# A change to a kernel

A Trainium2 kernel in raw Bass. Each change is traced through the code before it is run; then its result is given, and at the end why.

## The inputs

From the reference program:

~~~python
D_MODEL = 1024
BATCH = 1
SEQ = 512
DEPTH = 2
CHUNK = 64
N_META = 16
Q_BLOCK = 128
HEAD_DIM = 64
DIFF_WIDTH = D_MODEL // 2
FOX_WIDTH = D_MODEL - DIFF_WIDTH
DIFF_HEADS = DIFF_WIDTH // (2 * HEAD_DIM)
FOX_HEADS = FOX_WIDTH // HEAD_DIM
ROT_DIM = HEAD_DIM // 4
ROPE_THETA = 500000.0
RMS_EPS = 1e-6
SUBLN_EPS = 1e-5
COL_SIZES = (DIFF_WIDTH, DIFF_WIDTH, DIFF_WIDTH, DIFF_WIDTH,
             FOX_WIDTH, FOX_WIDTH, FOX_WIDTH, FOX_HEADS, FOX_WIDTH)
D_IN = 4 * DIFF_WIDTH + 4 * FOX_WIDTH + FOX_HEADS
DEPTH_2 = 1
MEM_LEN = 256
NSA_HEADS = 8
NSA_KV_HEADS = 2
NSA_GROUP = NSA_HEADS // NSA_KV_HEADS
SB_HEADS = 8
MIX_WIDTH = (NSA_HEADS + SB_HEADS) * HEAD_DIM
CMP_LEN = 32
CMP_STRIDE = 16
CMP_HIDDEN = 256
SEL_BLOCK = 64
SEL_TOPK = 16
WINDOW = 512
ROT_DIM_2 = HEAD_DIM // 4
MEM_HEADS = 4
D_FF = 2816
NORM_EPS = 1e-6
NEG = -1e30
FORCE_SCORE = 1e4
KV_W = NSA_KV_HEADS * HEAD_DIM
IN_COLS = sum(IN_SPLITS)
_drawn_inputs = setup_inputs
def setup_inputs(seed=0):
    out = dict(first_inputs(seed))
    for name, value in second_inputs(seed + 1).items():
        if name != "x":
            out[name + "_2"] = value
    return out
def setup_inputs(seed=0):
    import zlib
    import numpy as np
    out = dict(_drawn_inputs(seed))
    spreads = {}
    factors = {'forget_bias': 3.593,
     'subln_gain': 5.716,
     'nsa_q_norm_2': 8.0,
     'nsa_kc_norm_2': 8.0,
     'nsa_ks_norm_2': 8.0,
     'nsa_kw_norm_2': 8.0,
     'cmp_pos_k_2': 8.0,
     'cmp_pos_v_2': 3.254,
     'mem_x_norm_2': 8.0,
     'mem_kv_norm_2': 8.0,
     'mem_q_norm_2': 8.0,
     'mem_k_norm_2': 8.0,
     'ffn2_norm_2': 3.24}
    for name, (base, spread) in spreads.items():
        noise = np.random.default_rng([zlib.crc32(name.encode()), seed]).standard_normal(out[name].shape)
        drawn = base * np.exp(spread * noise) if base else spread * noise
        out[name] = __import__('jax').numpy.asarray(drawn.astype(out[name].dtype))
    for name, factor in factors.items():
        out[name] = (out[name] * factor).astype(out[name].dtype)
    return out
~~~

## The kernel

This version passes the check below. Parts that the changes do not touch are left out, as marked.

~~~python
import math
from contextlib import ExitStack
import numpy as np
import concourse.bass as bass
from concourse import mybir
F32 = mybir.dt.float32
F32R = mybir.dt.float32r
I32 = mybir.dt.int32
ALU = mybir.AluOpType
ACT = mybir.ActivationFunctionType
AX = mybir.AxisListType
D = 1024
T = 512
M = 16
L = M + T
# ... lines 16 to 18 left out
CW = 1056
# ... lines 20 to 59 left out
PART = {key: i for i, key in enumerate(k for k, _, s in CHUNKS if s)}
# ... lines 61 to 90 left out
        self.sem, self.n, self.at = sem, 0, Values()
# ... lines 92 to 111 left out
    def wait_ge(self, sem, value):
        if value > self.seen.get(sem, 0):
            self.e.wait_ge(sem, value)
            self.seen[sem] = value
def program(nc, wstream, wpairs, xT, memT, pos, const, param, out):
# ... lines 117 to 120 left out
    with ctx:
# ... lines 122 to 125 left out
        def sb(name, shape, dt=F32, at=None):
            return (at or ctx).enter_context(nc.sbuf_tensor(name, shape, dt))
        tile, rows, sums, rot = signal("tile"), signal("rows"), signal("sums"), signal("rot")
        score, flip, pv, turn, one_mm = signal("score"), signal("flip"), signal("pv"), signal("turn"), signal("one_mm")
        w_hi, x_hi, sq, a_out = signal("w_hi"), signal("x_hi"), signal("sq"), signal("a_out")
        prob, a_flip, a_end, a_one = signal("prob"), signal("a_flip"), signal("a_end"), signal("a_one")
        acc, x_norm, v_lo, v_out, roped = signal("acc"), signal("x_norm"), signal("v_lo"), signal("v_out"), signal("roped")
        peak, v_flip, mixed, v_end, v_one = signal("peak"), signal("v_flip"), signal("mixed"), signal("v_end"), signal("v_one")
        w_lo, x_lo, p_meta, p_one = signal("w_lo"), signal("x_lo"), signal("p_meta"), signal("p_one")
        s_hi, s_lo, w_sum = signal("s_hi"), signal("s_lo"), signal("w_sum")
        every = [s_hi, s_lo, w_sum, tile, rows, sums, rot, score, flip, pv, turn, one_mm, w_hi, x_hi, sq, a_out, prob, a_flip, a_end,
                 a_one, acc, x_norm, v_lo, v_out, roped, peak, v_flip, mixed, v_end, v_one, w_lo, x_lo, p_meta, p_one]
# ... lines 138 to 155 left out
        wh = [sb(f"wh{i}", [128, CW], F32R) for i in range(2)]
        wl = [sb(f"wl{i}", [128, CW], F32R) for i in range(2)]
# ... lines 158 to 168 left out
        rst = sb("rst", [128, L])
        tmpn = sb("tmpn", [128, 2, L])
# ... lines 171 to 173 left out
        osb, fin = tmpn, xb
        PS = ctx.enter_context(nc.psum_tensor("ps", [128, 8 * 512], F32))
# ... lines 176 to 197 left out
        LF = sb("LF", [128, 3, 40], at=one)
        one.close()
        mid = ExitStack()
        cs = sb("cs", [128, 2, T], at=mid)
        cos2, sin2 = cs[:, 0, :], cs[:, 1, :]
# ... lines 203 to 210 stand in the diff
        KSW = sb("KSW", [128, 2, 2, 2, T], F32R, at=nsa)
        VSW = sb("VSW", [128, 4, 256], at=nsa)
        Gt = sb("Gt", [128, 4, 24], at=nsa)
        KC = sb("KC", [128, 2, 32], at=nsa)
        VC = sb("VC", [128, 8, 64], at=nsa)
# ... lines 216 to 225 left out
        SPb = sb("SPb", [128, 2, 4, T], at=two)
        Ab = sb("Ab", [128, 2, 4, T], at=two)
        RT = sb("RT", [128, 2, T], at=two)
        two.close()
# ... lines 230 to 270 left out
        for i, (key, _, whole) in enumerate(CHUNKS):
            slot_user[i] = (whole, key)
        pair_raw = raw + rawx + [HF[:, 4 * T:6 * T], HF[:, 6 * T:8 * T], xs[:, :, :].rearrange("p a b -> p (a b)")]
        pair_wh, pair_wl = wh + whx, wl + wlx
# ... lines 275 to 299 left out
        def early_room(st):
            return [tile["wout", 1, 7]] if st == "ffn1" else [v_out["mo", 7], v_lo["ffn1", "act", 21],
# ... lines 302 to 348 left out
        def split_hi(e, on, p):
            if p >= len(PARTS):
                return
            c = CHUNK[PARTS[p]]
            n = CHUNKS[c][1]
            on.wait_ge(d_raw[c % 2], 16 * (c // 2 + 1))
            if p >= 2:
                on.wait_ge(*tile[PARTS[p - 2]])
            for s in half_handed(p):
                on.wait_ge(*s)
            e.activation(wh[p % 2][:, 0:n], raw[c % 2][:, 0:n], ACT.Copy).then_inc(*w_hi(p))
        def split_lo(e, on, p):
            if p >= len(PARTS):
                return
            c = CHUNK[PARTS[p]]
            n = CHUNKS[c][1]
            on.wait_ge(*w_hi[p])
            e.tensor_tensor(wl[p % 2][:, 0:n], raw[c % 2][:, 0:n], wh[p % 2][:, 0:n].bitcast(F32),
                            ALU.subtract).then_inc(*w_lo(p))
# ... lines 368 to 371 left out
        def split_lo_dve(e, on, p):
            c = CHUNK[PARTS[p]]
            on.wait_ge(*w_hi[p])
            e.tensor_tensor(wl[p % 2][:, 0:1024], raw[c % 2][:, 0:1024], wh[p % 2][:, 0:1024].bitcast(F32),
                            ALU.subtract).then_inc(*s_lo(*PARTS[p]))
# ... lines 377 to 380 left out
        def early_tile(e, on, key, o, n, x_hi_of, x_lo_of, src, between=None):
# ... lines 382 to 397 left out
        def feature_tile(e, on, key, o, n, c0, x, src=None, nk=KT, col=None, last=True):
# ... lines 399 to 431 left out
        def norm_pe(e, on, st, n, halves, k0, a0, extra=None):
# ... lines 433 to 441 left out
        def norm_act_scale(e, on, st, n, halves, k0, last, r):
            o = split_cols(PS[:, 512 * k0:512 * (k0 + halves)], halves, n // halves)
            on.wait_ge(*sums[st, last, halves - 1])
            e.activation(three(r, halves), o, ACT.Ln, bias=1e-6).then_inc(*a_one(st, "ln"))
            on.wait_ge(*a_one[st, "ln"])
            e.activation(r, r, ACT.Exp, scale=-0.5).then_inc(*a_one(st, "scale"))
        def gained_hi(e, on, st, k, src, gain, dh, *ready):
            for s in ready:
                on.wait_ge(*s)
            e.activation(dh, src, ACT.Copy, scale=gain).then_inc(*x_hi(st, k))
        def gained_lo(e, on, st, k, src, gain, dh, dl):
            on.wait_ge(*x_hi[st, k])
            e.scalar_tensor_tensor(dl, src, gain, dh.bitcast(F32), ALU.mult, ALU.subtract).then_inc(*v_lo(st, k))
        def turned_scale_pe(e, on, st, firsts, r, of=(0, 2, 4, 6)):
# ... lines 456 to 465 left out
        bank, turns = {}, {}
        def pair(key, of=(0, 2, 4, 6)):
# ... lines 468 to 542 left out
        def token_pe(e, on, v, l, ncols, x, firsts, until, src=None, of=tuple(range(8))):
# ... lines 544 to 629 left out
        def last_values_act(e, on, l):
            for i in (1, 3):
                on.wait_ge(*token_done("vb0", l, i, 5))
                on.wait_ge(*v_one["rt", "n%d" % l])
                e.activation(VB[:, i, 0:256], token_out("vb0", l, i, 256), ACT.Copy, scale=rT[:, i:i + 1]).then_inc(
# ... lines 635 to 643 left out
        def proj_act(e, on, l):
# ... lines 645 to 658 left out
            for c in range(2):
                v = "va%d" % c
                split_hi(e, on, PART[v, l, 0] + 2)
                for i in (1, 3):
                    on.wait_ge(*token_done(v, l, i, 5))
                    on.wait_ge(*v_one["rt", st])
                    e.activation(VA[:, i, 256 * c:256 * c + 256], token_out(v, l, i, 256), ACT.Copy,
                                 scale=rT[:, i:i + 1]).then_inc(*a_out(v, l, i))
# ... lines 667 to 674 left out
            for c in range(8):
# ... lines 676 to 679 left out
                e.activation(G[:, c, c0:c0 + n], G[:, c, c0:c0 + n], ACT.Silu).then_inc(*a_out(*key))
                if c == 0:
                    on.wait_ge(*v_one["scan", l])
                    e.activation(NCh[0:8, :], Pb1[0:8, 1, :], ACT.Copy).then_inc(*a_one("nch", l))
            e.preload_act_table_set(LN_EXP)
        def proj_dve(e, on, l):
# ... lines 686 to 688 left out
            for j, (kind, c) in enumerate(FEATS):
# ... lines 690 to 714 left out
                if j == 3:
                    turned_scale_dve(e, on, st, 5, rT)
                    on.wait_ge(*x_hi[st, KT - 1])
                    on.wait_ge(*v_lo[st, KT - 1])
# ... lines 719 to 744 left out
            e.scalar_tensor_tensor(b_, z_, 0.0, a_, ALU.min, ALU.subtract).then_inc(*v_one("forget", l))
# ... lines 746 to 758 left out
            e.tensor_tensor_scan(ncm, onesr, PS[0:8, 512 * b + 112:512 * b + 640], 0.0, ALU.mult,
                                 ALU.subtract).then_inc(*v_one("scan", l))
            gate(1)
            on.wait_ge(*a_one["nch", l])
            e.tensor_tensor(NCh[32:40, :], ncm, NCh[0:8, :].bitcast(F32), ALU.subtract).then_inc(*v_one("ncl", l))
# ... lines 764 to 774 left out
        def lambda_dve(e, on):
            for l in range(2):
                b = 8 * l
                on.wait_ge(*a_one["lam", l])
                e.tensor_tensor(small[:, b + 4:b + 5], small[:, b + 3:b + 4], small[:, b + 2:b + 3],
                                ALU.subtract).then_inc(*v_one("lam", l, 2))
# ... lines 781 to 815 left out
        class Plan:
# ... lines 817 to 874 left out
            def bank(self, u):
                wide = len(self.items[u].blocks) > 4
                return self.flip_banks[0 if wide else self.number[u] % len(self.flip_banks)]
        def begin_pe(e, on, plan, s):
            for u in plan.begin.get(s, []):
# ... lines 880 to 885 left out
                r.then_inc(*score(plan.name, u))
        def attention_pe(e, on, plan):
# ... lines 888 to 890 left out
            for s in range(plan.steps):
# ... lines 892 to 902 left out
                for u in plan.flips.get(s - 1, []):
# ... lines 904 to 909 left out
                    if u == plan.jobs[0] and plan.layer is not None:
                        on.wait_ge(*v_out["vb0", plan.layer, 4])
                        on.wait_ge(*a_out["vb0", plan.layer, 3])
# ... lines 913 to 921 left out
        def attention_act(e, on, plan):
            units, name = plan.units, plan.name
            for s in range(plan.steps):
# ... lines 925 to 940 left out
                for u in plan.flips.get(s, []):
                    if not plan.on_dve[u]:
# ... lines 943 to 946 left out
                        e.activation(plan.PT[i % 2][:, 0:n], PS[:, lo:lo + n], ACT.Copy).then_inc(*a_flip(name, u))
                for key, k in plan.ends.get(s, []):
                    end_act(e, on, plan, key, k)
        def attention_dve(e, on, plan):
            units, name = plan.units, plan.name
            def maximum(u):
                x = units[u]
                lo = 512 * x.banks[0] + x.o0
                on.wait_ge(*score[name, u])
# ... lines 956 to 960 left out
            for s in range(plan.steps):
# ... lines 962 to 976 left out
                if 0 <= u < len(units) and units[u].pair:
                    q0, q, n = units[u - 1].total[0], units[u].total[0], units[u].n
                    p0, p1 = plan.slot(u - 1)[:, 0:n], plan.slot(u)[:, 0:n]
# ... lines 980 to 983 left out
                    e.scalar_tensor_tensor(q, q, neglam[units[u].group[1]], q0, ALU.mult, ALU.mult).then_inc(
                        *v_one("ratio", name, u))
                    on.wait_ge(*v_one.now())
                    e.scalar_tensor_tensor(p0, p1, q, p0, ALU.mult, ALU.add).then_inc(*mixed(name, u))
# ... lines 988 to 1074 left out
        def end_act(e, on, plan, key, k):
# ... lines 1076 to 1098 left out
            elif (key[0], k) in (("diff", 5), ("fox", 2), ("mem", 2), ("nsa1", 5)):
# ... lines 1100 to 1107 left out
                e.activation(dh[:, t0:t0 + ntile, c0:c0 + nq], ending(f, ntile, nq), ACT.Copy).then_inc(*x_hi("ao", *key))
        def end_dve(e, on, plan, key, k):
# ... lines 1110 to 1124 left out
            if kind == "diff":
# ... lines 1126 to 1128 left out
                q0 = small[:, 52:56]
# ... lines 1130 to 1133 left out
                elif k == 2 and i >= 0:
                    e.reciprocal(q0, rs[:, i % 2, 0:8:2]).then_inc(*v_end(*key, "q0"))
                    on.wait_ge(*v_end.now())
                    e.tensor_tensor(ms, ms, q0, ALU.mult).then_inc(*v_end(*key, "ms1"))
                    on.wait_ge(*v_end.now())
                    e.tensor_tensor(ms, ms, q0, ALU.mult).then_inc(*v_end(*key, "ms"))
                elif k == 3:
                    on.wait_ge(*a_end[key + ("rms",)])
                    if i >= 0:
                        e.tensor_tensor(ms, ms, q0, ALU.mult).then_inc(*v_end(*key, "scale"))
# ... lines 1144 to 1194 left out
        def end_low(e, on, key, signal_):
# ... lines 1196 to 1201 left out
            e.tensor_tensor(dl[:, t0:t0 + ntile, c0:c0 + nq], ending(f, ntile, nq),
                            dh[:, t0:t0 + ntile, c0:c0 + nq].bitcast(F32), ALU.subtract).then_inc(*signal_("ao", *key))
        MS = Pb1[:, 3, 272:528]
        def meta_pe(e, on, key, k):
            _, kind, l = key
            Q, K, V, nh, hd = (QA, KA, VA, 4, 128) if kind == "diff" else (QB, KB, VB, 8, 64)
            if k == 0:
# ... lines 1209 to 1217 left out
                r.then_inc(*one_mm("meta", kind, l, "score"))
# ... lines 1219 to 1237 left out
        def meta_dve(e, on, key, k):
# ... lines 1239 to 1244 left out
            if k == 1:
                on.wait_ge(*one_mm["meta", kind, l, "score"])
# ... lines 1247 to 1250 left out
                e.tensor_tensor(P3, three(ps, 8), mx.unsqueeze(2).to_broadcast([16, 8, 16]), ALU.subtract).then_inc(
# ... lines 1252 to 1325 left out
        def residual_pe(e, on, name, x, n, c0, put, src=None):
# ... lines 1327 to 1356 left out
        def wout_act(e, on, l):
            n, c0 = shape(l, "out")
            st = "n1" if l == 0 else "fin"
            for c in range(KT):
# ... lines 1361 to 1365 left out
                if l:
                    dst = xb[:, c % 2, 0:T] if c else scratch[:, 3, 0:T]
                    if c > 2:
                        on.wait_ge(*acc["gain", c - 2])
                    e.activation(dst, src, ACT.Square, scale=P_("g_final", c, c + 1)).then_inc(*sq("gain", c))
        def wout_dve(e, on, l):
            n, c0 = shape(l, "out")
            st = "n1" if l == 0 else "fin"
            for c in range(KT):
# ... lines 1375 to 1377 left out
                dst = three(h[:, c, c0:c0 + n], halves)
                e.tensor_tensor(dst, dst, out_of(key, n), ALU.add).then_inc(*v_out(*key))
# ... lines 1380 to 1388 left out
        def parts_pool(e, on, first, last):
            for q in range(PART[first], PART[last] + 1):
                split_lo(e, on, q + 2)
# ... lines 1392 to 1403 left out
        def final_dve(e, on):
# ... lines 1405 to 1407 left out
            e.tensor_tensor(r2, PS[:, 512 * bank["gain"]:512 * bank["gain"] + T], r, ALU.mult).then_inc(*v_one("r2", 0))
# ... lines 1409 to 1430 left out
        def mixed_high(e, on, st, i):
            on.wait_ge(*x_norm[(st,) + MADE[i]])
            e.activation(mixed_rows(XSh, i), MIXED[i], ACT.Copy).then_inc(*x_hi(st, "x", i))
        def mixed_dve(e, on, st):
            r, _ = token_scale(st)
            def low(i):
                on.wait_ge(*x_norm[(st,) + MADE[i]])
                on.wait_ge(*x_hi[st, "x", i])
                e.tensor_tensor(mixed_rows(XSl, i), MIXED[i], mixed_rows(XSh, i).bitcast(F32), ALU.subtract).then_inc(
# ... lines 1440 to 1445 left out
            def turn_(i):
# ... lines 1447 to 1453 left out
                elif i == 4:
                    on.wait_ge(*x_norm[st, "t", 3])
                    on.wait_ge(*v_lo[st, "x", 1])
# ... lines 1457 to 1472 left out
        def pair_high(e, on, st, q):
# ... lines 1474 to 1478 left out
            e.activation(pair_wh[half_at(st, q)][:, 0:1024], src[:, 0:1024], ACT.Copy).then_inc(*s_hi(st, u, i))
        def pair_low(e, on, st, q):
# ... lines 1481 to 1484 left out
            e.tensor_tensor(pair_wl[s][:, 0:1024], src[:, 0:1024], pair_wh[s][:, 0:1024].bitcast(F32),
                            ALU.subtract).then_inc(*s_lo(st, u, i))
        def pair_sum(e, on, st, u, name):
            of = {role: pair_raw[s][:, 0:1024] for role, s in HOME[u].items()}
            if name == "a":
# ... lines 1490 to 1493 left out
                dst, x, y = of["a"], of["21"], of["22"]
            elif name == "c":
                on.wait_ge(*pair_loaded(st, u, "11"))
                on.wait_ge(*w_sum[st, "a", u])
                dst, x, y = of["21"], of["21"], of["11"]
            elif name == "b":
# ... lines 1500 to 1502 left out
                dst, x, y = of["11"], of["11"], of["a"]
            else:
# ... lines 1505 to 1507 left out
                dst, x, y = of["12"], of["12"], of["11"]
            e.tensor_tensor(dst, x, y, ALU.add).then_inc(*w_sum(st, name, u))
        def pairs_pe(e, on, st):
            for q in range(7 * PAIRS):
# ... lines 1512 to 1515 left out
                on.wait_ge(*v_lo[st, "x", i])
# ... lines 1517 to 1525 left out
        def pair_gates(e, on, st, u):
# ... lines 1527 to 1532 left out
            e.activation(three(gates_, 4), three(ends, 4)[:, :, 0:256], ACT.Silu).then_inc(*a_out(st, "pair", u))
        def pairs_act(e, on, st):
# ... lines 1535 to 1537 left out
            for q in range(n):
                u, i = q // 7, q % 7
                if i == 1:
                    if u:
                        on.wait_ge(*v_out[st, "two", u - 1])
                    on.wait_ge(*tile[st, "pair", u, 0])
                    e.activation(alone, pair_out(u, 0), ACT.Copy).then_inc(*a_out(st, "first", u))
# ... lines 1545 to 1548 left out
            for f in range(2):
                split_hi(e, on, PART[st + "k", f])
                act_high(e, on, st, f)
            pair_gates(e, on, st, PAIRS - 1)
        def pairs_dve(e, on, st):
            def add(name, u, dst, i, other, sign, *ready):
# ... lines 1555 to 1557 left out
                if sign > 0:
                    r = e.tensor_tensor(dst, pair_out(u, i), other, ALU.add)
                else:
                    r = e.scalar_tensor_tensor(dst, pair_out(u, i), -1.0, other, ALU.mult, ALU.subtract)
                r.then_inc(*v_out(st, name, u))
            def products(u):
                f = PLAIN + 2 * u
                on.wait_ge(*a_out[st, "pair", u])
# ... lines 1566 to 1570 left out
            for q in range(n):
# ... lines 1572 to 1578 left out
                if i == 3:
                    ready = [v_out[st, "hidden", u - 1]] if u else []
                    add("end11", u, END["end11"], 2, alone, 1, a_out[st, "first", u], *ready)
                if i == 4:
                    add("two", u, second, 3, alone, 1, v_out[st, "end11", u])
                    add("five", u, fifth, 1, second, 1, v_out[st, "two", u])
# ... lines 1585 to 1604 left out
        def act_high(e, on, st, f):
            on.wait_ge(*(tile[st, "pair", PAIRS - 1, f // 2] if f < OUTER else tile[st + "k", f - OUTER]))
            on.wait_ge(*act_made(st, f))
            e.activation(act_at(XSh, f), hidden(f), ACT.Copy).then_inc(*x_hi(st, "act", f))
        def act_low(e, on, st, f):
            on.wait_ge(*x_hi[st, "act", f])
            on.wait_ge(*act_made(st, f))
            e.tensor_tensor(act_at(XSl, f), hidden(f), act_at(XSh, f).bitcast(F32), ALU.subtract).then_inc(
                *v_lo(st, "act", f))
# ... lines 1614 to 1617 left out
        def ffn_pe(e, on, st):
            if st == "ffn2":
                next_pair(6)
            for f in range(PLAIN):
                ps = claim(on, pair((st, f)), 2, v_out[st, "up", f])
                for s, part in enumerate(("g", "u")):
# ... lines 1624 to 1630 left out
            for f in range(FT):
                on.wait_ge(*x_hi[st, "act", f])
                on.wait_ge(*v_lo[st, "act", f])
                if f < OUTER:
# ... lines 1635 to 1637 left out
                    for m in range(KT):
                        if f == 0:
                            outs[m] = claim(on, down_bank(m), 1, v_out[st, "d", m])
                        r = mm3(e, outs[m], wh[p % 2][:, 128 * m:128 * m + 128], wl[p % 2][:, 128 * m:128 * m + 128],
                                act_at(XSh, f), act_at(XSl, f), f == 0, False)
                    r.then_inc(*tile(st + "k", f))
            for m in range(KT):
# ... lines 1645 to 1647 left out
                for f in range(OUTER, FT):
                    w0 = 128 * (f - OUTER)
                    r = mm3(e, outs[m], wh[p % 2][:, w0:w0 + 128], wl[p % 2][:, w0:w0 + 128], act_at(XSh, f),
                            act_at(XSl, f), False, f == FT - 1)
                r.then_inc(*tile(st + "d", m))
        def ffn_act(e, on, st):
            split_hi(e, on, PART[st + "g", 0] + 2)
            if st == "ffn1":
# ... lines 1656 to 1663 stand in the diff
                on.wait_ge(*v_out[st, "gate", f])
                e.activation(xb[:, f % 2, 0:T], xb[:, f % 2, 0:T], ACT.Silu).then_inc(*a_out(st, "silu", f))
                mixed = ((0, 1), (2, 3), (5, 6), ())[f]
                if f:
                    for i in mixed[:1]:
                        mixed_high(e, on, st, i)
                if 0 < f < PLAIN - 1:
                    split_hi(e, on, PART[st + "u", f] + 2)
                if f + 2 < PLAIN:
                    split_hi(e, on, PART[st + "g", f + 1] + 2)
# ... lines 1674 to 1678 left out
            for f in range(OUTER):
                for g in acts_due(f):
                    act_high(e, on, st, g)
                split_hi(e, on, PART[st + "k", f] + 2)
                if st == "ffn1" and f == OUTER - 2:
                    rotary_act(e, on)
            for m in range(KT):
                split_hi(e, on, PART[st + "d", m] + 2)
# ... lines 1687 to 1691 left out
        def ffn_dve(e, on, st):
# ... lines 1693 to 1695 left out
            def scaled_out(f):
                b = bank[st, f]
# ... lines 1698 to 1703 left out
                e.tensor_tensor(tmpn[:, f % 2, 0:T], PS[:, 512 * b + 512:512 * b + 1024], r, ALU.mult).then_inc(
                    *v_out(st, "up", f))
            def product(f):
                on.wait_ge(*v_out[st, "up", f])
                on.wait_ge(*a_out[st, "silu", f])
                e.tensor_tensor(hidden(f), xb[:, f % 2, 0:T], tmpn[:, f % 2, 0:T], ALU.mult).then_inc(
# ... lines 1710 to 1745 left out
            for f in range(OUTER):
                for g in acts_due(f):
                    act_low(e, on, st, g)
                if st == "ffn1":
                    if f < KT:
                        on.wait_ge(*sq["gain", f])
                        e.scalar_tensor_tensor(h[:, f, M:L], h[:, f, M:L], P_("g_final", f, f + 1), rst[:, 0:T],
# ... lines 1753 to 1767 left out
        def ffn_pool(e, on, st):
            split_lo(e, on, PART[st + "g", 1])
            split_lo(e, on, PART[st + "u", 1])
# ... lines 1771 to 1814 left out
        MIX = [("nq", 0), ("qs", 0), ("nq", 1), ("qs", 1), ("nq", 2), ("qs", 2), ("nq", 3), ("qs", 3), ("nk", 0), ("nk", 1)]
        NORMED = [x for x in MIX if x[0][0] == "n"]
        SWAPS = [(kind, l, c) for l in range(2) for kind in ("dq", "dk") for c in range(4)]
        def hooks(j):
            found = [("rope", MIX[j - 3])] if 3 <= j < 13 and MIX[j - 3] in NORMED else []
            return found + ([("norm", MIX[j - 1])] if 1 <= j < 11 and MIX[j - 1] in NORMED else [])
# ... lines 1821 to 1837 left out
        def head_out_dve(e, on, key, r):
# ... lines 1839 to 1841 left out
            e.tensor_tensor(x_, PS[:, 512 * bank[key]:512 * bank[key] + n], r, ALU.mult).then_inc(*v_out(*key))
# ... lines 1843 to 1853 left out
        def head_norm_act(e, on, key):
            n, _, s = head_cols(key)
            b = bank[("norm",) + key]
# ... lines 1857 to 1880 left out
        def head_rope_dve(e, on, key):
# ... lines 1882 to 1884 left out
            if i:
                on.wait_ge(*a_out[NORMED[i - 1] + ("high", 1)])
# ... lines 1887 to 1892 left out
            b = bank[("rope",) + key]
# ... lines 1894 to 1896 left out
        def head_low_dve(e, on, key):
            u = scratch[:, 0, 0:head_cols(key)[0]]
            for g, (p0, p1, highs, lows) in enumerate(highs_lows(key)):
                on.wait_ge(*a_out[key + ("high", g)])
                on.wait_ge(*roped[key + ("add",)])
                for j, dst in enumerate(lows):
                    r = e.tensor_tensor(dst, u[p0:p1, :], highs[0].bitcast(F32), ALU.subtract)
            r.then_inc(*roped(*key, "low"))
        def head_rope_act(e, on, key):
            n, _, _ = head_cols(key)
            on.wait_ge(*roped[key + ("add",)])
            for g, (p0, p1, highs, lows) in enumerate(highs_lows(key)):
                for dst in highs:
                    r = e.activation(dst, scratch[p0:p1, 0, 0:n], ACT.Copy)
                r.then_inc(*a_out(*key, "high", g))
# ... lines 1912 to 1917 left out
        def hooks_dve(e, on, j, between=None):
            for what, key in hooks(j):
                if what == "norm":
                    head_norm_dve(e, on, key)
                else:
                    head_rope_dve(e, on, key)
# ... lines 1924 to 1929 stand in the diff
            x = normed("mix")
            for s in range(2):
                claim(on, pair(("kc", s), SINGLES), 1, v_out["kc", s])
                feature_tile(e, on, ("kc", s), out_of(("kc", s), T), T, M, x)
                if s == 0:
                    norm_pe(e, on, "mix", T, 1, pair("mix", SINGLES), SUMMED("mix"))
                else:
                    turned_scale_pe(e, on, "mix", [128 * i for i in range(4)], rst, SINGLES)
            for j, key in enumerate(MIX):
# ... lines 1939 to 1943 left out
            for v in range(3):
                for half in token_pe(e, on, "nv", v, 264, x, starts2, lambda i: (a_out["nv", v, i],), of=TOKENS):
# ... lines 1946 to 1949 left out
            for c in range(4):
                key = ("ks", c)
                claim(on, pair(key, SINGLES), 1, v_out[key])
                feature_tile(e, on, key, out_of(key, T), T, M, x)
        def mix_act(e, on):
            p = PART["kc", 0]
            norm_act_scale(e, on, "mix", T, 1, bank["mix"], 0, rst[:, 0:T])
            split_hi(e, on, p + 2)
            split_hi(e, on, p + 3)
            for j, key in enumerate(MIX):
                split_hi(e, on, PART[key] + 2)
                hooks_act(e, on, j)
# ... lines 1962 to 1967 stand in the diff
                    e.preload_act_table_set(LN_EXP)
            def gates_out(v, i):
                ps = token_out("nv", v, i, 264)
                on.wait_ge(*token_done("nv", v, i, 4))
                if v:
                    on.wait_ge(*v_out["nv", v, i])
                else:
                    on.wait_ge(*v_one["rt"])
                    e.activation(VSW[:, i, :], ps[:, 0:256], ACT.Copy, scale=rT[:, i:i + 1])
                e.activation(Gt[:, i, 8 * v:8 * v + 8], ps[:, 256:264], ACT.Exp, scale=rTneg[:, i:i + 1]).then_inc(
                    *a_out("nv", v, i))
            for v in range(3):
                for half in range(2):
                    j = 10 + 2 * v + half
                    split_hi(e, on, PART["nv", v, half] + 2)
                    hooks_act(e, on, j)
                    if j in KEYS_AT:
                        keys_act(e, on, KEYS_AT.index(j))
                    if half == 0:
                        for i in range(3):
                            gates_out(v, i)
# ... lines 1989 to 2001 stand in the diff
            for s in range(2):
                src, r = PS[:, 512 * bank["kc", s]:512 * bank["kc", s] + T], rst[:, 0:T]
                on.wait_ge(*tile["kc", s])
                if s:
                    on.wait_ge(*v_one["y", 0])
                for g, (a, b) in enumerate(((0, 64), (64, 128))):
                    e.tensor_tensor(X2[0:64, g, :], src[a:b, :], r[a:b, :], ALU.mult)
                    w = e.tensor_tensor(X2[64:128, g, 0:T - 1], src[a:b, 1:T], r[a:b, 1:T], ALU.mult)
                w.then_inc(*v_out("kc", s))
# ... lines 2011 to 2020 left out
            e.tensor_scalar(rTneg[:, 0:4], rT[:, 0:4], -1.0, None, ALU.mult, ALU.bypass).then_inc(*v_one("rt"))
            for j, key in enumerate(MIX):
                r = rst[:, 0:T]
                if j == 9:
# ... lines 2025 to 2038 stand in the diff
                    e.tensor_copy(hid[:, s, :, :], PS[:, 512 * HELD:512 * HELD + 1024].rearrange(
                        "p (a b) -> p a b", a=2)[:, :, 0:64]).then_inc(*v_one("hid", s))
                if j < 9:
                    hooks_dve(e, on, j)
            def values_out(v, i):
                src = token_out("nv", v, i, 256).rearrange("p (a b d) -> p a b d", a=2, b=2)
                on.wait_ge(*token_done("nv", v, i, 4))
                on.wait_ge(*v_one["zeros"])
# ... lines 2047 to 2061 left out
                if v:
                    values_out(v, 3)
            on.wait_ge(*a_out["nv", 2, 3])
            e.tensor_scalar(Gt[:, :, :], Gt[:, :, :], 1.0, None, ALU.add, ALU.bypass).then_inc(*v_one("gates", 0))
            on.wait_ge(*v_one.now())
# ... lines 2067 to 2079 stand in the diff
                claim(on, HELD, 2, v_one["hid", s])
            c = CHUNK["w1", t]
            ww = raw[c % 2]
            on.wait_ge(d_raw[c % 2], 16 * (c // 2 + 1))
            on.wait_ge(*v_one["y", s])
# ... lines 2085 to 2114 left out
        def keys_act(e, on, k):
            ps = PS[:, 512 * HELD:512 * HELD + 64]
            if k == 0:
                on.wait_ge(*one_mm["keys", 0])
                e.activation(x_, ps, ACT.Copy).then_inc(*a_one("keys", 0))
# ... lines 2120 to 2126 left out
        def keys_dve(e, on, k):
            ce = small[:, 64:192].rearrange("p (c h n) -> p c h n", c=2, h=2)
            if k == 0:
# ... lines 2130 to 2138 left out
                on.wait_ge(*v_one["zeros"])
# ... lines 2140 to 2146 left out
            else:
# ... lines 2148 to 2150 left out
                on.wait_ge(*a_out["nk", 1, "high", 1])
# ... lines 2152 to 2159 left out
                for g, (a, b) in enumerate(((0, 64), (64, 128))):
                    for a_, b_ in ((0, 64), (64, 128)):
                        r = e.tensor_copy(KC[a_:b_, g, :], kcx[a:b, 64 + 32 * g:96 + 32 * g])
                r.then_inc(*v_one("kc"))
        ONE_BANK = 7
        def compressed_pe(e, on, i, k):
            c0 = 128 * i
            if k == 0:
                ps = claim(on, ONE_BANK, 1, v_one["cmp", i, "sub"])
                on.wait_ge(d_cst2, 16)
                on.wait_ge(*v_one["kc"])
# ... lines 2171 to 2175 left out
                r.then_inc(*one_mm("cmp", i, "score"))
# ... lines 2177 to 2189 left out
        def compressed_act(e, on, i, k):
# ... lines 2191 to 2194 left out
            elif k == 5:
                on.wait_ge(*one_mm["cmp", i, "flip"])
                e.activation(scratch[:, 1, 0:256], ps[:, 0:256], ACT.Copy).then_inc(*a_one("cmp", i, "flip"))
            elif k == 7:
# ... lines 2199 to 2201 left out
                e.activation(OA[:, i % 2, :], ps, ACT.Copy).then_inc(*a_one("cmp", i, "out"))
        def compressed_dve(e, on, i, k):
# ... lines 2204 to 2207 left out
            if k == 1:
                on.wait_ge(*one_mm["cmp", i, "score"])
                e.tensor_reduce(mx, S3, AX.X, ALU.max).then_inc(*v_one("cmp", i, "max"))
            elif k == 2:
                on.wait_ge(*v_one["cmp", i, "max"])
                e.tensor_tensor(P3, S3, mx.unsqueeze(2).to_broadcast([128, 8, 32]), ALU.subtract).then_inc(
# ... lines 2214 to 2262 left out
        def nsa_plan():
            units, begins = [], []
            for i in range(4):
# ... lines 2266 to 2268 left out
                for br in range(2):
                    key, c0, n = ("nsa%d" % br, i), 128 * i, 128 * (i + 1)
                    for m in range(8):
# ... lines 2272 to 2276 left out
                        units.append(Unit(
                            terms=terms, n=n, o0=0, banks=(u % 3, 1),
                            ready=[(a_out, ("nk", 1, "high", 1)), (roped, ("nk", 1, "low")), (v_one, ("gates", 1))],
# ... lines 2280 to 2284 left out
            return Plan("nsa", units, [Pb2], PT2, (3, 4), [(tile, ("ks", 3))], begins)
# ... lines 2286 to 2290 left out
            k = SB.index((a, j))
            return PS[:, 512 * sb_bank(k):512 * sb_bank(k) + T - 128 * j]
        def sb_pe(e, on):
            def begin(k):
# ... lines 2295 to 2302 stand in the diff
            begin(1)
            end_pe(e, on, plans["nsa"], *plans["nsa"].held)
            for k in range(len(SB) + 3):
                if 2 <= k < len(SB) + 2:
                    a, j = SB[k - 2]
                    u, q0 = a % 2, 128 * j
                    n, ps = T - q0, sb_psum(a, j)
                    on.wait_ge(*v_out["sb", "sp", a, j])
                    r = e.matmul(ps, C("tri"), SPb[:, u, j, 0:n], start=False, stop=True, skip_group_check=True)
                    if j < 3:
                        on.wait_ge(*v_out["sb", "rt", a, j + 1])
                        r = e.matmul(ps[:, 128:n], C("negone"), RT[:, u, q0 + 128:T], start=False, stop=True,
# ... lines 2315 to 2318 left out
                if k >= 3 and SB[k - 3][1] == 0:
                    a = SB[k - 3][0]
                    u, t_ = a % 2, a // 2
                    if u == 0:
                        claim(on, 6 + t_ % 2, 1, a_out["sb", "out", t_])
                    o = PS[:, 512 * (6 + t_ % 2):512 * (7 + t_ % 2)]
                    on.wait_ge(*prob["sb", a, 0])
                    for j in range(4):
                        vt = VSB[:, j, t_, 2 * u:2 * u + 2, :]
# ... lines 2328 to 2330 left out
        def sb_act(e, on):
            for k in range(len(SB) + 3):
                if k < len(SB):
# ... lines 2334 to 2336 left out
                    e.activation(e_, e_, ACT.Exp).then_inc(*a_out("sb", "exp", a, j))
                    on.wait_ge(*a_out["sb", "exp", a, j])
                    e.activation(e_, e_, ACT.Ln, bias=1.0).then_inc(*a_out("sb", "ln", a, j))
# ... lines 2340 to 2343 left out
                if k >= 3 and SB[k - 3][1] == 0 and SB[k - 3][0] % 2:
                    a = SB[k - 3][0]
                    t_ = a // 2
                    f, before = place(("sb", t_))
                    on.wait_ge(*pv["sb", a])
                    on.wait_ge(*ao_lo(before))
                    e.activation(fin[:, f, 0:T], PS[:, 512 * (6 + t_ % 2):512 * (7 + t_ % 2)], ACT.Copy).then_inc(
# ... lines 2351 to 2356 stand in the diff
                    a, j = SB[k]
                    u, n = a % 2, T - 128 * j
                    o = sb_psum(a, j)
                    on.wait_ge(*score["sb", a, j])
                    if k == 0:
# ... lines 2362 to 2367 left out
                if 1 <= k < len(SB) + 1:
# ... lines 2369 to 2371 left out
                    on.wait_ge(*a_out["sb", "ln", a, j])
                    if a >= 2:
                        on.wait_ge(*one_mm["suffix", a - 2, 0])
                    e.tensor_tensor(sp, Ab[:, u, j, 0:n], sb_psum(a, j), ALU.max).then_inc(*v_out("sb", "sp", a, j))
                if 2 <= k < len(SB) + 2:
                    a, j = SB[k - 2]
                    u, q0 = a % 2, 128 * j
                    n = T - q0
# ... lines 2380 to 2384 left out
                        e.tensor_copy(RT[:, u, 384:512], sp).then_inc(*v_out("sb", "rt", a, 3))
                    elif j:
                        on.wait_ge(*one_mm["suffix", a, j])
                        on.wait_ge(*v_out["sb", "rt", a, j + 1])
                        e.tensor_copy(RT[:, u, q0:q0 + 128], sp[:, 0:128])
                        e.tensor_tensor(RT[:, u, q0 + 128:T], RT[:, u, q0 + 128:T], sp[:, 128:n], ALU.add).then_inc(
                            *v_out("sb", "rt", a, j))
        def sb_pool(e, on):
            for t_ in range(4):
                f, _ = place(("sb", t_))
# ... lines 2395 to 2400 stand in the diff
            for c in residual_pe(e, on, ("wout2",), mix_ao, T, M, lambda key: pair(key, SINGLES)):
                if c == 6:
                    norm_pe(e, on, "memkv", 256, 1, pair("memkv", SINGLES), [(3, acc["mem", 7])])
            for c in range(2):
                claim(on, pair(("mk", c), SINGLES), 1, v_out["mk", c])
# ... lines 2406 to 2415 left out
            for half in token_pe(e, on, "mv", 0, 256, normed("memkv"), [0, 128], lambda i: (a_out["mv", 0, i],),
# ... lines 2417 to 2421 left out
            def mo_cols(m, a, b, group):
                p, w = PART["mo", m // 4], 128 * (m % 4)
                hh, ll = wh[p % 2], wl[p % 2]
# ... lines 2425 to 2428 left out
                o = PS[:, 512 * bank["mo", m] + a:512 * bank["mo", m] + b]
# ... lines 2430 to 2445 left out
        def memory_act(e, on):
            for c in range(KT):
                split_hi(e, on, PART["wout2", c] + 2)
                gained_hi(e, on, "memx", c, h[:, c, M:L], P_("g_memx", c, c + 1), xmh[:, c, :], v_out["wout2", c])
                square(e, on, "memx", c, h[:, c, M:L], [v_out["wout2", c]], slot_free("memx", c, {0: [], 1: [], 2: []}))
                for k in (2 * c - 2, 2 * c - 1) if 1 <= c < 5 else ():
# ... lines 2452 to 2454 left out
                    dst = scratch[:, 3, 256:512] if k else scratch[:, 3, 0:256]
                    e.activation(dst, hm[:, k, :], ACT.Square).then_inc(*sq("mem", k))
                if c == 6:
                    norm_act_scale(e, on, "memkv", 256, 1, bank["memkv"], 0, rstm[:, :])
            for c in range(2):
                split_hi(e, on, PART["mk", c] + 2)
                head_square_act(e, on, ("mk", c), [sums["memkv", 0, 0]])
            norm_act_scale(e, on, "memx", T, 1, bank["memx"], 0, rst[:, 0:T])
            split_hi(e, on, PART["mq", 0] + 2)
# ... lines 2464 to 2466 left out
            split_hi(e, on, PART["mq", 1] + 2)
            head_norm_act(e, on, ("mq", 0))
            head_square_act(e, on, ("mq", 1), [sums["memx", 0, 0]])
            split_hi(e, on, PART["mv", 0, 0] + 2)
            head_norm_act(e, on, ("mq", 1))
            for i in range(2):
                on.wait_ge(*token_done("mv", 0, i, 2))
                on.wait_ge(*v_one["rt", "memkv"])
                e.activation(VM[:, i, :], token_out("mv", 0, i, 256), ACT.Copy, scale=rTm[:, i:i + 1]).then_inc(
                    *a_out("mv", 0, i))
            split_hi(e, on, PART["mv", 0, 1] + 2)
            attention_act(e, on, plans["mem"])
            for half in range(2):
                for m in range(4 * half, 4 * half + 4):
                    if m == 3:
                        split_hi(e, on, PART["mo", 0] + 2)
                    gained_hi(e, on, "ffn2", m, h[:, m, M:L], P_("g_ffn2", m, m + 1), xh[:, m, M:L], v_out["mo", m])
                    square(e, on, "ffn2", m, h[:, m, M:L], [], slot_free("ffn2", m, {0: [], 1: [], 2: []}))
            split_hi(e, on, PART["mo", 1] + 2)
        def memory_dve(e, on):
            on.wait_ge(*pv["sb", 7])
            e.memset(QM[:, :, :], 0.0).then_inc(*v_one("qm"))
            for c in range(KT):
                key = ("wout2", c)
                on.wait_ge(*tile[key])
                e.tensor_tensor(h[:, c, M:L], h[:, c, M:L], PS[:, 512 * bank[key]:512 * bank[key] + T], ALU.add).then_inc(
# ... lines 2493 to 2558 left out
        for t_ in range(4):
# ... lines 2560 to 2577 left out
        def scalar(e, on):
# ... lines 2579 to 2588 left out
            e.activation(maskR[:, :], xb[:, 0, 128:328], ACT.Copy).then_inc(*a_one("ident"))
# ... lines 2590 to 2599 left out
        def vector(e, on):
            e.memset(tmpn[:, 0, 0:128], 0.0).then_inc(*v_one("warm"))
# ... lines 2602 to 2652 left out
        def sync(e, on):
# ... lines 2654 to 2674 left out
            on.wait_ge(*a_out["sb", "out", 3])
# ... lines 2676 to 2756 left out
    at, out = 0, []
# ... lines 2758 to 2761 left out
def weights(a):
# ... lines 2763 to 2781 left out
    q, kc, vc, ks, vs, kw, vw, gt, qs, kk, vv = pieces_of(a["w_in_2"][0], (512,) + (128,) * 6 + (24, 512, 512, 512))
# ... lines 2783 to 2806 left out
    for st in ("ffn1", "ffn2"):
# ... lines 2808 to 2859 left out
~~~

## The check

Each version is built for the chip and then run in the instruction-level simulator with its race detector on. The run must end, and the outputs must be finite and agree with the reference within bounds. A version can fail by a data race, a semaphore race, a deadlock, NaN or inf, wrong values, a read of memory that it has not written, or a refusal by the build. The simulator fills memory that was never written with NaN and refuses most reads of bytes that still belong to an earlier tile.

## Change 1, to the kernel above

~~~diff
--- before.py
+++ after.py
@@ -203,8 +203,9 @@
         two = ExitStack()
         cst2 = sb("cst2", [128, NCONST - NC1], at=two)
         strictR = sb("strictR", [128, 128], F32R, at=two)[:, :]
-        QS = sb("QS", [128, 8, T], at=two)
-        KS = sb("KS", [128, 4, T], at=two)
+        QS = sb("QS", [128, 8, T], F32R, at=two)
+        KS = sb("KS", [128, 4, T], F32R, at=two)
+        KSL = sb("KSL", [128, 2, T], F32R, at=two)
         VSB = sb("VSB", [128, 4, 4, 4, 64], at=two)
         nsa = ExitStack()
         QN = sb("QN", [128, 8, T], F32R, at=nsa)
@@ -1656,8 +1657,8 @@
                 final_act(e, on)
                 split_hi(e, on, PART[st + "u", 0] + 2)
             else:
+                norm_act_scale(e, on, st, T, 1, bank[st], 0, rst[:, 0:T])
                 split_hi(e, on, PART[st + "u", 0] + 2)
-                norm_act_scale(e, on, st, T, 1, bank[st], 0, rst[:, 0:T])
             for f in range(PLAIN):
                 if f == PLAIN - 1:
                     pair_high(e, on, st, 0)
@@ -1924,6 +1925,34 @@
                     if between:
                         between()
                     head_low_dve(e, on, key)
+        def break_key(a):
+            if a < 4:
+                return KS[:, a, :]
+            return wh[PART["ks", a // 2] % 2][:, T * (a % 2):T * (a % 2) + T]
+        def break_key_low(c):
+            return KSL[:, c, :] if c < 2 else wl[PART["ks", c] % 2][:, 0:T]
+        def break_high_act(e, on, key):
+            kind, c = key
+            on.wait_ge(*v_out[key])
+            for g, (p0, p1) in enumerate(((0, 64), (64, 128))):
+                src = tmpn[p0:p1, c % 2, 0:T]
+                if kind == "qs":
+                    r = e.activation(QS[p0:p1, 2 * c + g, :], src, ACT.Copy)
+                else:
+                    e.activation(break_key(2 * c + g)[p0:p1], src, ACT.Copy)
+                    r = e.activation(break_key(2 * c + g)[64 - p0:128 - p0], src, ACT.Copy)
+            r.then_inc(*a_out(*key, "high"))
+        def break_low_dve(e, on, key):
+            kind, c = key
+            on.wait_ge(*a_out[key + ("high",)])
+            for g, (p0, p1) in enumerate(((0, 64), (64, 128))):
+                src = tmpn[p0:p1, c % 2, 0:T]
+                if kind == "qs":
+                    dst, high = QS[64 - p0:128 - p0, 2 * c + g, :], QS[p0:p1, 2 * c + g, :]
+                else:
+                    dst, high = break_key_low(c)[p0:p1], break_key(2 * c + g)[p0:p1]
+                r = e.tensor_tensor(dst, src, high.bitcast(F32), ALU.subtract)
+            r.then_inc(*v_lo(*key))
         KEYS_AT = (10, 11, 14)
         starts2 = [M + 128 * i for i in range(4)]
         def mix_pe(e, on):
@@ -1962,6 +1991,8 @@
                 if key in NORMED:
                     i = NORMED.index(key)
                     head_square_act(e, on, key, [x_norm[NORMED[i - 1]]] if i else [])
+                else:
+                    break_high_act(e, on, key)
                 if j == 7:
                     on.wait_ge(*v_one["hid", 1])
                     e.activation(hid[:, :, :, :], hid[:, :, :, :], ACT.Gelu_apprx_tanh).then_inc(*a_one("gelu"))
@@ -1989,13 +2020,12 @@
                 gates_out(v, 3)
             on.wait_ge(d_cst2, 16)
             e.activation(strictR, C("strictT"), ACT.Copy).then_inc(*a_one("strict"))
+            for c in range(2):
+                split_hi(e, on, PART["ks", c] + 2)
             for c in range(4):
-                split_hi(e, on, PART["ks", c] + 2)
+                break_high_act(e, on, ("ks", c))
         def mix_dve(e, on):
             on.wait_ge(*tile["ffn1d", 7])
-            for k in range(8):
-                a = 64 * (1 - k % 2)
-                e.memset(QS[a:a + 64, k, :], 0.0)
             e.memset(VC[:, :, :], 0.0)
             e.memset(VSB[:, :, :, :, :], 0.0).then_inc(*v_one("zeros"))
             on.wait_ge(*a_one["mix", "scale"])
@@ -2025,14 +2055,14 @@
                     hooks_dve(e, on, j, lambda: head_out_dve(e, on, key, r))
                 elif key in NORMED:
                     head_out_dve(e, on, key, r)
+                    if j and MIX[j - 1][0] == "qs":
+                        break_low_dve(e, on, MIX[j - 1])
                 else:
                     src, c = PS[:, 512 * bank[key]:512 * bank[key] + T], key[1]
                     on.wait_ge(*tile[key])
-                    on.wait_ge(*v_one["zeros"])
-                    for a in (0, 64):
-                        w = e.scalar_tensor_tensor(QS[a:a + 64, 2 * c + a // 64, :], src[a:a + 64, :], 0.125,
-                                                   r[a:a + 64, :], ALU.mult, ALU.mult)
-                    w.then_inc(*v_out(*key))
+                    if c >= 2:
+                        on.wait_ge(*v_lo["qs", c - 2])
+                    e.scalar_tensor_tensor(tmpn[:, c % 2, 0:T], src, 0.125, r, ALU.mult, ALU.mult).then_inc(*v_out(*key))
                 if j in (3, 7):
                     s = j // 4
                     on.wait_ge(*tile["w1", j])
@@ -2067,13 +2097,17 @@
             e.reciprocal(Gt[:, :, :], Gt[:, :, :]).then_inc(*v_one("gates", 1))
             for c in range(4):
                 on.wait_ge(*tile["ks", c])
-                e.tensor_tensor(KS[:, c, :], PS[:, 512 * bank["ks", c]:512 * bank["ks", c] + T], rst[:, 0:T],
+                on.wait_ge(*(v_lo["ks", c - 2] if c >= 2 else v_lo["qs", c + 2]))
+                e.tensor_tensor(tmpn[:, c % 2, 0:T], PS[:, 512 * bank["ks", c]:512 * bank["ks", c] + T], rst[:, 0:T],
                                 ALU.mult).then_inc(*v_out("ks", c))
+                if c:
+                    break_low_dve(e, on, ("ks", c - 1))
+            break_low_dve(e, on, ("ks", 3))
         def mix_pool(e, on):
             on.wait_ge(*tile["ffn1d", 7])
             e.memset(Y[0][:, :, 64:66, :], 0.0)
             e.memset(Y[1][:, :, 64:66, :], 0.0).then_inc(*p_one("y"))
-            parts_pool(e, on, ("kc", 0), ("ks", 3))
+            parts_pool(e, on, ("kc", 0), ("ks", 1))
         def compress_pe(e, on, t):
             s, v, j0 = t // 4, t % 4 // 2, 4 * (t % 2)
             if t % 4 == 0:
@@ -2295,8 +2329,12 @@
                 a, j = SB[k]
                 q0 = 128 * j
                 ps = claim(on, sb_bank(k), 1, prob["sb", a, j])
-                on.wait_ge(*v_out["ks", 3])
-                e.matmul(ps[:, 0:T - q0], KS[:, a // 2, q0:q0 + 128], QS[:, a, q0:T], start=True, stop=False)
+                p0 = 64 * (a % 2)
+                on.wait_ge(*a_out["ks", 3, "high"])
+                on.wait_ge(*v_lo["ks", 3])
+                e.matmul(ps[:, 0:T - q0], break_key(a)[:, q0:q0 + 128], QS[:, a, q0:T], start=True, stop=False)
+                e.matmul(ps[:, 0:T - q0], break_key_low(a // 2)[p0:p0 + 64, q0:q0 + 128], QS[p0:p0 + 64, a, q0:T],
+                         start=False, stop=False)
                 on.wait_ge(*a_one["strict"])
                 e.matmul(ps[:, 0:128], identR[:, :], strictR, start=False, stop=True).then_inc(*score("sb", a, j))
             begin(0)
@@ -2351,6 +2389,9 @@
                         *a_out("sb", "out", t_))
                     on.wait_ge(*a_out.now())
                     e.activation(xh[:, 4 + t_, M:L], fin[:, f, 0:T], ACT.Copy).then_inc(*x_hi("ao", "sb", t_))
+                    if t_ >= 2:
+                        on.wait_ge(*score["sb", 2 * t_ + 1, 0])
+                        split_hi(e, on, PART["wout2", t_ - 2])
         def sb_dve(e, on):
             for k in range(len(SB) + 3):
                 if k < len(SB):
@@ -2395,6 +2436,8 @@
                 on.wait_ge(*x_hi["ao", "sb", t_])
                 e.tensor_tensor(xl[:, 4 + t_, M:L], fin[:, f, 0:T], xh[:, 4 + t_, M:L].bitcast(F32),
                                 ALU.subtract).then_inc(*x_lo("ao", "sb", t_))
+                if t_ >= 2:
+                    split_lo(e, on, PART["wout2", t_ - 2])
         def mix_ao(k):
             return [s["ao", "nsa1", 3] if k < 4 else s["ao", "sb", k - 4] for s in (x_hi, x_lo)]
         def memory_pe(e, on):
~~~

### Trace

1. Hunks in order.
   - Allocation: `QS` and `KS` become F32R, and a new `KSL` [128,2,T] F32R goes into `two`.
   - ffn2 ACT: `norm_act_scale` moves ahead of `split_hi(u0+2)`.
   - Helpers: `break_key`, `break_key_low`, `break_high_act`, `break_low_dve` over `tmpn`, `QS`, `KS`, `KSL`, `wh`, `wl`; signals `a_out(..,"high")` and `v_lo`.
   - mix_act: high halves for qs and ks; splits for wout2 0 and 1 removed.
   - mix_dve: QS memset and zeros wait removed; qs and ks results go to `tmpn`.
   - mix_pool: range ends at ks 1.
   - sb_pe: two score matmuls. sb_act and sb_pool: the wout2 0 and 1 splits.

2. Arithmetic for head a=5 (c=2, g=1, p0=64). `break_key(5)` is `wh[PART["ks",2]%2][:, 512:1024]`, inside 1056 columns. Both halves receive K_hi from `tmpn[64:128]`. `QS[64:128,5]` holds Q_hi and `QS[0:64,5]` holds Q_lo. The 128-row matmul gives K_hi·Q_hi + K_hi·Q_lo, and the 64-row one adds K_lo·Q_hi. Head 0 is the mirror image. The old product used the same pairing of head and half, with 0.125 on Q and `rst` on both. Every partition of `QS[:, a]` is now written, so the removed memset leaves no hole.

3. Operands. `break_low_dve` reads `tmpn[p0:p1]` and `high` at p0: both SBUF inputs start in one quadrant, which avoids the hang the Trainium skill describes for Vector inputs in different quadrants. A shifted output partition also occurs in the `X2[64:128]` write from `src[a:b]`. The scores cover T-q0 ≤ 512 columns in one bank, with start=True first over the full width and the strict matmul last. The 64-row matmul sits between 128-row ones, one to a block, and each later block in that bank first waits, through `claim`, for `prob` of the block before it.

4. Is `tmpn` overwritten before its readers finish? qs 0 and qs 1 take slots 0 and 1. qs 2 (j=5) waits `v_lo["qs",0]`, made at j=2; qs 3 (j=7) waits `v_lo["qs",1]`, made at j=4. `v_lo["qs",3]` is made at j=8, since MIX[8] is ("nk",0), NORMED, and MIX[7] is qs. ks 0 waits `v_lo["qs",2]`, ks 1 `v_lo["qs",3]`, ks 2 `v_lo["ks",0]`, ks 3 `v_lo["ks",1]`. Each low step first waited for ACT's high step, so both readers are covered. Whether a head norm uses `tmpn` is in left-out lines.

5. Cycle between ACT and DVE? At j=1 ACT runs `hooks_act`, then waits `v_out["qs",0]`, which DVE makes at the top of its own j=1. DVE at j=2 waits ACT's high from j=1. At j=3 ACT's rope hook needs DVE's `roped add`, which comes after `v_out["qs",1]`; the new ACT wait is then already met. At j=7 the high step precedes ACT's wait for `hid 1`, and DVE makes qs 3 before hid. At j=8 DVE waits ACT's j=7 high, which precedes gelu in ACT order. For ks, ACT splits ks 2 and ks 3 (needing tiles ks 0 and ks 1), then takes high 0. DVE emits `v_out["ks",0]`, then `v_out["ks",1]`, and only then waits high 0. High 1 needs the already emitted `v_out["ks",1]`, and the final low 3 follows `v_out["ks",3]`. No cycle appears.

6. Keys stored in `wh` and `wl`. Slot ks 2 still holds PE's weights until `tile["ks",2]`. DVE waits that tile before `v_out["ks",2]`, and ACT writes `wh` after it. The low write to `wl` is on DVE after the same tile. Pool's `split_lo` reads of `wh` came before PE used `wl`. The slots of ks 2 and ks 3 differ in parity if the parts are consecutive, as the old +2 look-ahead implies. No other split lands there: ACT stops at ks 1+2, and Pool at `PART["ks",1]+2`.

7. Reuse of these slots. At t_=2 ACT waits `score["sb",5,0]`; heads 4 and 5 are the users of the ks 2 slot, and j=0 is the last block because the suffix uses j+1. At t_=3 it waits `score["sb",7,0]`. Pool's `split_lo` waits `w_hi`, so the low keys in `wl` are equally dead. `score` is incremented by the third matmul, after both key reads, and the Trainium skill says MATMULs complete in program order. Memory then starts at `PART["wout2",0]+2`, so parts 0 and 1 are split once each.

8. Could the later wout2 split block sync? The load of wout2 2 must wait for part 0's split, and the load after it for part 1's. The printed sync wait is `a_out["sb","out",3]`, made by ACT before split 1. Anything NSA needs behind those loads would hang, but the rest of sync is left out. `cst2` is already required in mix.

9. First read of the new names: PE waits `a_out["ks",3,"high"]` and `v_lo["ks",3]`. In-order ACT covers all highs, and DVE's chain of low steps covers all QS and KSL lows. Key tuples agree: ("ks",3)+("high",) against `a_out(*key,"high")`, and `v_lo(*key)`. Removed `v_one["zeros"]` guarded only QS for this block; the VSB writes keep their own wait.

10. The swapped ffn2 lines: `norm_act_scale` needs `sums["ffn2",0,0]`. That needs squares already issued in memory_act, and only weights up to u0 unless PE sums after u1. The PE placement is left out; a hang would need the sum behind the second pair. The write to `rst` follows squares that waited `v_out["mo",m]`, after DVE's earlier reads.

11. Space grows by 2·512·4 = 4096 bytes per partition in `two`; the total cannot be formed. Memory buffers that reuse `two` start with `QM` after `pv["sb",7]` and the sync wait on sb out 3, both after the last scores.

12. Weighing: no printed line gives a failure. The riskiest new access is keeping keys of heads 4 to 7 in the weight buffers, closed by `on.wait_ge(*score["sb", 2 * t_ + 1, 0])` and by the removed early splits. Residual doubt lies in unseen users of `tmpn`, the sync order and the 4 KiB. The forecast is a pass.

Verdict before the run: it passes the check (chance of passing: 80 in 100).

### Result

The version passed the check.

## Why change 1 passed

A near version failed with a data race:

~~~text
RaceCondition: Single-core race (core 0)
WRITE(tmpn) without proper synchronization with prior op READ(tmpn) which is DVE instruction #1061, but this WRITE is only synchronized with DVE instructions through #1059.
Prior Instruction I-17925 : DVE TensorTensor wait:S[s_a_out]>=79 out=[dt.float32r@KSL_set:[[1024, 64], [1, 512]]] in=[dt.float32@tmpn_set:[[1056, 64], [1, 512]], dt.float32@KS_set:[[2048, 64], [1, 512]]] op=AluOpType.subtract 
Current Instruction I-17928 : DVE TensorTensor wait:S[s_tile]>=202 out=[dt.float32@tmpn_set:[[1056, 128], [1, 512]]] in=[dt.float32@ps_set+512:[[4096, 128], [1, 512]], dt.float32@rst_set:[[528, 128], [1, 512]]] op=AluOpType.mult  update:S[s_v_out]++1
~~~

From that version to this one:

~~~diff
--- before.py
+++ after.py
@@ -2061,4 +2061,6 @@
                     src, c = PS[:, 512 * bank[key]:512 * bank[key] + T], key[1]
                     on.wait_ge(*tile[key])
+                    if c >= 2:
+                        on.wait_ge(*v_lo["qs", c - 2])
                     e.scalar_tensor_tensor(tmpn[:, c % 2, 0:T], src, 0.125, r, ALU.mult, ALU.mult).then_inc(*v_out(*key))
                 if j in (3, 7):
@@ -2096,4 +2098,5 @@
             for c in range(4):
                 on.wait_ge(*tile["ks", c])
+                on.wait_ge(*(v_lo["ks", c - 2] if c >= 2 else v_lo["qs", c + 2]))
                 e.tensor_tensor(tmpn[:, c % 2, 0:T], PS[:, 512 * bank["ks", c]:512 * bank["ks", c] + T], rst[:, 0:T],
                                 ALU.mult).then_inc(*v_out("ks", c))
~~~

The easiest place to break is the reuse of the two `tmpn` slots that now stage the qs and ks results. `break_low_dve` reads a slot, and two chunks later DVE overwrites it. The rule comes from the message: a later DVE write must be synchronised with the earlier DVE read. Issue order on the one queue did not count.

In the near version, I-17925 is the first subtraction of `break_low_dve` for ("ks", 0). It reads `tmpn` and `KS` at offset 0 and writes `KSL` at offset 0. I-17928 is the ks 2 product, which writes slot 0 over 128 partitions and waits only on `s_tile`. DVE was synchronised only through #1059, while the read is #1061.

The passing code adds `v_lo["ks", c - 2] if c >= 2 else v_lo["qs", c + 2]` before each ks write, and `v_lo["qs", c - 2]` before the qs 2 and qs 3 writes. `v_lo` is incremented by the second subtraction, after both reads. Each low step first waits for `a_out[key + ("high",)]`, so ACT's reads are finished too. The qs wait guards the same kind of reuse.

On a chip. No chip run of this version is shown, and a pass in the simulator leaves that open.

The trace in hindsight. The forecast was right. Step 4 decided it: it traced both slots and named the `v_lo` wait before each reuse, which is exactly what the near version lacked. Recounted: `v_lo["qs",0]` is made at j=2, `v_lo["qs",1]` at j=4, `v_lo["qs",3]` at j=8, and `KSL` adds 4096 bytes. The pass settles, for the simulator, the doubts left open on other users of `tmpn` (step 4), the sync order (step 8), the PE placement of the ffn2 sum (step 10) and space (step 11); these rested on left-out lines. Step 6 assumed consecutive parts, and step 11 guessed which buffers reuse `two`. Step 12 ranked the keys held in `wh` and `wl` above the `tmpn` reuse, though step 4 had already closed the latter.

To carry over. When a change stages results in a two-slot buffer that later steps of the same engine read, check that each overwrite comes behind a wait on a signal raised after the last read of that slot, or behind an explicit drain, since this checker does not accept DVE queue order for it.
